# A change to a kernel

A Trainium2 kernel in raw Bass. Each change is traced through the code before it is run; then its result is given, and at the end why.

## The inputs

From the reference program:

~~~python
D_MODEL = 1024
BATCH = 1
SEQ = 256
DEPTH = 1
PLE_DIM = 256
HEAD_DIM = 64
D_MIX = D_MODEL
SB_HEADS = D_MIX // 2 // HEAD_DIM
RET_HEADS = D_MIX // 2 // HEAD_DIM
SB_WIDTH = SB_HEADS * HEAD_DIM
RET_WIDTH = RET_HEADS * HEAD_DIM
D_IN = 3 * SB_WIDTH + 4 * RET_WIDTH
Q_BLOCK = 128
RET_CHUNK = 128
ROPE_BASE = 10000.0
N_EXPERTS = 32
TOP_K = 4
D_EXPERT = D_MODEL
SWIGLU_LIMIT = 7.0
SWIGLU_ALPHA = 1.702
MOE_BLOCK = 128
EPS = 1e-6
GRID_W = 64
N_Q_HEADS = 8
N_KV_HEADS = 2
Q_PER_KV = N_Q_HEADS // N_KV_HEADS
ATTN_WIDTH = N_Q_HEADS * HEAD_DIM
KV_WIDTH = N_KV_HEADS * HEAD_DIM
ROPE_THETA = 10000.0
AXIAL_DIM = HEAD_DIM // 2
SSD_D_INNER = D_MODEL
SSD_HEADDIM = 64
SSD_HEADS = SSD_D_INNER // SSD_HEADDIM
SSD_GROUPS = 2
SSD_HEADS_PER_GROUP = SSD_HEADS // SSD_GROUPS
SSD_STATE = 128
CONV_K = 5
CHUNK = 128
CONV_CH = SSD_D_INNER + 2 * SSD_GROUPS * SSD_STATE
N_BRANCH = 2
D_FF = ((8 * D_MODEL // 3 + 255) // 256) * 256
D_IN_PROJ = sum(IN_SPLITS)
def setup_inputs(seed=0):
    out = dict(first_inputs(seed))
    for name, value in second_inputs(seed + 1).items():
        if name != "x":
            out[name + "_2"] = value
    return out
def setup_inputs(seed=0):
    import zlib
    import numpy as np
    out = dict(_drawn_inputs(seed))
    spreads = {}
    factors = {'sb_q_gain': 2.984,
     'b_up_gate': 4.549,
     'b_down': 5.169,
     'g_ple_norm': 8.0,
     'q_norm_2': 8.0,
     'k_norm_2': 8.0,
     'conv_b_2': 2.752}
    for name, (base, spread) in spreads.items():
        noise = np.random.default_rng([zlib.crc32(name.encode()), seed]).standard_normal(out[name].shape)
        drawn = base * np.exp(spread * noise) if base else spread * noise
        out[name] = __import__('jax').numpy.asarray(drawn.astype(out[name].dtype))
    for name, factor in factors.items():
        out[name] = (out[name] * factor).astype(out[name].dtype)
    return out
~~~

## The kernel

This version passes the check below. Parts that the changes do not touch are left out, as marked.

~~~python
from contextlib import ExitStack
import numpy as np
import concourse.bass as bass
from concourse import mybir
F32 = mybir.dt.float32
F32R = mybir.dt.float32r
I32 = mybir.dt.int32
U32 = mybir.dt.uint32
ALU = mybir.AluOpType
ACT = mybir.ActivationFunctionType
AX = mybir.AxisListType
P = 128
T = 256
NTB = T // P
D = 1024
KC = D // P
HD = 64
# ... lines 18 to 63 left out
B_GG = 10 * HD
# ... lines 65 to 69 left out
NBC = B_DSK + SSDH
# ... lines 71 to 108 left out
def build_program(nc, a, out):
# ... lines 110 to 131 left out
    piece("ple_proj", a["w_ple_proj"][0], 2, D)
# ... lines 133 to 136 left out
    piece("kv", w_in2[:, 512:768], KC, 256)
# ... lines 138 to 147 left out
    for j in range(FC // 2):
        piece(("ffn_down", j), a["w_down_2"][0][256 * j:256 * (j + 1), :], 2, D)
# ... lines 150 to 158 left out
        before = sum(1 for k in keys if raw_slot(k) == s and number[k] <= number[key])
# ... lines 160 to 162 left out
    with ExitStack() as ctx:
        def sb(name, cols, dt=F32, parts=P):
            return ctx.enter_context(nc.sbuf_tensor(name, [parts, cols], dt))
        sems = {}
# ... lines 167 to 180 stand in the diff
            sems[n] = ctx.enter_context(nc.semaphore(n))
        landed = [ctx.enter_context(nc.semaphore(f"landed{s}")) for s in range(RING)]
        ring = sb("ring", RING * SLOT)
        cst = sb("cst", NCST)
        bc = sb("bc", NBC)
        arena = sb("arena", 22 * 1024)
        vecT = sb("vecT", NVEC)
        stat = sb("stat", 128)
# ... lines 189 to 192 left out
        PS = ctx.enter_context(nc.psum_tensor("PS", [P, 8, 512], F32))
# ... lines 194 to 202 left out
        def area(at, n, parts=P):
            return arena[0:parts, at:at + n]
        def t3(ap, b):
            return ap.rearrange("p (b n) -> p b n", b=b)
        def banks(b, n):
            return PS[:, b:b + n, :].rearrange("p b n -> p (b n)")
        def parts_at(name, byte, cols):
            return nc.alloc_sbuf_tensor_at(name, [P, cols], F32R, offset=byte)[:, :]
        def pair(name, at_high, at_low, cols):
            return (parts_at(name + "_h", arena_byte + 4 * at_high, cols), parts_at(name + "_l", arena_byte + 4 * at_low, cols))
        X = area(0, 2048)
        XN = area(2048, 2048)
        XNT = pair("XNT", 4096, 6144, 2048)
        PR = [area(8192 + 1024 * g, 1024) for g in range(NSEG)]
        QKT = [area(15360, 1024), area(16384, 1024), PR[3], PR[4]]
        YT = pair("YT", 17408, 8192, 2048)
# ... lines 219 to 228 left out
        XNH, XNL = pair("XNS", 8192, 10240, 2048)
# ... lines 230 to 245 left out
        LGT = area(20544, 256, E)
        flag_f = area(20800, 100, 1)
        PIN = area(20992, 512)
        PT = pair("PT", 21504, 22016, 512)
# ... lines 250 to 256 stand in the diff
        ROTT = area(3584, 512)
        SQ2 = area(16432, 1280)
        ROTQ, ROTK = area(14384, 1024), area(15920, 512)
        QT = area(16432, 1024)
        KT = area(17456, 512)
        DT, ADT, CUM, CUMX, DTA = (area(17968 + 64 * j, 64) for j in range(5))
# ... lines 263 to 273 stand in the diff
        XDT = [area(13360 + 512 * j, 512) for j in range(2)]
        XOFF = [area(6144 + 512 * j, 512) for j in range(4)]
        Y = area(4096, 2048)
        NY = area(8192, 2048)
        N1P = area(14384, 1024)
        ACTT = pair("ACTT", 8192, 8192 + FC * 256, FC * 256)
# ... lines 280 to 284 left out
        HIGH = [parts_at(f"w_high{i}", ring_byte + 4 * SLOT * (RAW + i), SLOT) for i in range(BUF)]
        LOW = [parts_at(f"w_low{i}", ring_byte + 4 * SLOT * i, SLOT) for i in range(RAW)]
# ... lines 287 to 298 left out
            def link(ins):
                n[0] += 1
                ins.then_inc(sem(name), 1)
                eng.wait_ge(sem(name), n[0])
            return link, n
        def pairs_of(ap, tb):
            return ap[:, tb * D:(tb + 1) * D].rearrange("p (j n k) -> p j k n", j=KC // 2, k=2)
        def feature_pairs(ap, tb):
            return ap[:, tb * D:(tb + 1) * D].rearrange("p (j k n) -> p j k n", j=KC // 2, k=2)
        def block_part(ap, b):
            tb, h = divmod(b, 2)
            return ap.rearrange("p (c b n) -> p b c n", c=KC, b=NTB)[:, tb, 4 * h:4 * h + 4]
        def bcast(ap, mid):
            return ap.unsqueeze(1).to_broadcast([ap.shape[0], mid, ap.shape[1]])
        def spread_last(ap, n):
            return ap.unsqueeze(2).to_broadcast([ap.shape[0], ap.shape[1], n])
# ... lines 315 to 323 left out
        GAINS = [(B_GG, "ret_gn_gain"), (B_GB, "ret_gn_bias"), (B_RT, "b_router"), (B_DTB, "dt_bias_f_2"), (B_DTB + SSDH, "dt_bias_b_2"),
# ... lines 325 to 334 left out
        def _(sp):
# ... lines 336 to 345 left out
            for tb in range(NTB):
                sp.dma_start(X[:, tb * D:(tb + 1) * D], a["x"][0, tb * P:(tb + 1) * P, :]).then_inc(sem(("x_in0", "x_in1")[tb]), 16)
            for key in keys[:3]:
                load(key)
            sp.dma_start(pos_i[:, :], a["positions"].to_broadcast([P, T])).then_inc(sem("gains"), 16)
# ... lines 351 to 353 left out
            for at, name in GAINS:
                n = a[name].shape[1]
                sp.dma_start(bc[:, at:at + n], a[name].to_broadcast([P, n])).then_inc(sem("consts_late"), 16)
# ... lines 357 to 414 left out
            for n, (rows, at, cols) in enumerate(((0, 0, D), (P, D, D // 2), (P, D + D // 2, D // 2))):
                sp.wait_ge(sem("done"), n + 1)
                sp.dma_start(out[0, rows:rows + P, at % D:at % D + cols], X[:, at:at + cols]).then_inc(sem("out_stored"), 16)
            sp.wait_ge(sem("out_stored"), 3 * 16)
        @block.tensor
        def _(pe):
            def arrived(key):
                pe.wait_ge(sem("w_low"), number[key] + 1)
# ... lines 423 to 428 left out
            def norm_5_rows(tb):
                for c in range(KC):
                    ins = nc.tensor.transpose(PS[:, NORM_BANK[5] + c // 2, (c % 2) * 256 + tb * P:(c % 2) * 256 + (tb + 1) * P],
                                              t3(XN, 2)[:, tb, c * P:(c + 1) * P], ident)
                    if tb == 1 and c % 2:
                        ins.then_inc(sem("xnT_ps"), 1)
# ... lines 435 to 450 left out
            def half_transposes(src, bank, sem_name):
                for c in range(4):
                    for tb in range(NTB):
                        ins = nc.tensor.transpose(PS[:, bank + c // 2, (c % 2) * 256 + tb * P:(c % 2) * 256 + (tb + 1) * P],
                                                  t3(src, 2)[:, tb, c * P:(c + 1) * P], ident)
                ins.then_inc(sem(sem_name), 1)
# ... lines 457 to 488 left out
            def pair_group(tag, g, lhs, bank_of, first_rows=False):
                for tb in range(NTB):
                    for h in range(2):
# ... lines 492 to 495 left out
                        elif h == 1 and first_rows:
                            ins.then_inc(sem("first_rows"), 1)
            def half_group(tag, g, half, lhs, bank_of, first=0, last=7, first_rows=False, between=None):
                key = (tag, g, half) if half is not None else (tag, g)
                arrived(key)
                for tb in range(NTB):
                    ins = group_rows(key, lhs, half or 0, tb, bank_of(tb), first, last)
                    if tb == 0 and first_rows:
                        ins.then_inc(sem("first_rows"), 1)
# ... lines 505 to 546 left out
            def seg(g, half, between=None):
# ... lines 548 to 550 left out
                if half == 0 and at == 6:
                    pe.wait_ge(sem("proj_sb"), 5)
                half_group("in", g, half, XNT, lambda tb: 2 * (at % 2) + tb, between=between)
            def sb_z(b):
                if b == 0:
                    pe.wait_ge(sem("qkT"), 4)
                else:
                    pe.wait_ge(sem("sb_z_read"), b)
# ... lines 559 to 618 left out
            pe.wait_ge(sem("proj_sb"), 5)
# ... lines 620 to 624 left out
            def ret_scores(h):
                if h >= 4:
                    pe.wait_ge(sem("ret_w"), h - 3)
                elif h == 0:
                    pe.wait_ge(sem("proj_sb"), 6)
                elif h == 2:
                    pe.wait_ge(sem("sb_z_read"), 4)
# ... lines 632 to 652 left out
            pe.wait_ge(sem("proj_sb"), NSEG)
# ... lines 654 to 821 left out
            takes("xnT", 8, True)
# ... lines 823 to 834 left out
            for tb in range(NTB):
# ... lines 836 to 839 left out
                if tb == 0:
                    ins.then_inc(sem("first_rows"), 1)
            ins.then_inc(sem("w_used"), 1)
            norm_T(3)
            takes("xnT", 12, True)
# ... lines 845 to 862 left out
            token_rows("kv", 3, 256)
            def gates(i):
                g, half = divmod(i, 2)
                if half == 0:
                    if g == 0:
                        pe.wait_ge(sem("conv"), CC)
                    else:
                        pe.wait_ge(sem("gate2"), g)
                half_group("gates", g, half, XNT, lambda tb: 6 + tb)
            def scores(u):
                tb, h0 = u // 2, 4 * (u % 2)
                if u >= 1:
                    pe.wait_ge(sem("p_exp"), 4 * u)
                for i in range(4):
                    h = h0 + i
                    r = 64 * (h % 2)
                    ins = nc.tensor.matmul(PS[:, i % 2, (i // 2) * 256:(i // 2) * 256 + 256],
                                           t3(QT, 4)[r:r + 64, h // 2, tb * P:(tb + 1) * P],
# ... lines 881 to 900 stand in the diff
            for src, bank in ((QN, 4), (QSW, 0)):
                for c in range(4):
                    for tb in range(NTB):
                        ins = nc.tensor.transpose(PS[:, bank + c // 2, (c % 2) * 256 + tb * P:(c % 2) * 256 + (tb + 1) * P],
                                                  t3(src, 2)[:, tb, c * P:(c + 1) * P], ident)
            ins.then_inc(sem("qk2T_ps"), 1)
            pe.wait_ge(sem("qk2"), 2)
            for src, bank in ((KD, 2), (KSW, 3)):
                for kv in range(2):
                    for tb in range(NTB):
                        ins = nc.tensor.transpose(PS[:, bank, kv * 256 + tb * P:kv * 256 + (tb + 1) * P],
                                                  t3(src, 2)[:, tb, kv * P:(kv + 1) * P], ident)
            ins.then_inc(sem("qk2T_ps"), 1)
            gates(2), gates(3)
            pe.wait_ge(sem("qk2T"), 2)
# ... lines 916 to 923 left out
            pe.wait_ge(sem("pT2"), 4)
# ... lines 925 to 929 left out
            pe.wait_ge(sem("gate2"), 4)
# ... lines 931 to 951 left out
            def across_chunks(g):
                pe.wait_ge(sem("across"), 2 * g + 2)
                if g:
                    pe.wait_ge(sem("across"), 6)
                cbm = CBM[:, g * 768:(g + 1) * 768]
# ... lines 957 to 966 stand in the diff
                    g, half = divmod(FILL.index(v), 2)
# ... lines 968 to 975 stand in the diff
                if v in (5, 7):
                    across_chunks((v - 5) // 2)
            pe.wait_ge(sem("e_exp"), len(UNITS))
            half_group("attn_proj", 0, None, ATTT, lambda tb: 4 + tb, last=3)
            pe.wait_ge(sem("across"), 8)
            half_group("attn_proj", 1, None, ATTT, lambda tb: 6 + tb, last=3)
            norm_T(4)
            takes("xnT", 16, True)
            pe.wait_ge(sem("attn_out"), 2)
            pair_group("ssd_proj", 0, XNT, lambda tb: 4 + 2 * tb)
            pair_group("ssd_proj", 1, XNT, lambda tb: 5 + 2 * tb, first_rows=True)
# ... lines 987 to 989 left out
            pair_group("out2", 1, XNT, lambda tb: 5 + 2 * tb, first_rows=True)
            keep_busy(0, 2)
            pe.wait_ge(sem("xn"), 11)
            norm_5_rows(0)
            keep_busy(4, 4)
            pe.wait_ge(sem("xn"), 12)
            norm_5_rows(1)
            takes("xnT", 20)
# ... lines 998 to 1017 left out
            for tb in range(NTB):
                for n in range(2):
# ... lines 1020 to 1023 left out
                    if (tb, n) != (0, 0):
                        ins.then_inc(sem("first_rows"), 1)
        @block.scalar
        def _(act):
# ... lines 1028 to 1031 left out
            for at, name in RET_ROWS:
                act.dma_start(bc[0:1, at:at + HD], a[name]).then_inc(sem("gains"), 16)
            def later_gains():
# ... lines 1035 to 1043 left out
                for at, name in GATED_ROWS:
                    act.dma_start(bc[0:1, at:at + HD], a[name]).then_inc(sem("vecs"), 16)
# ... lines 1046 to 1057 left out
            def split(m):
                key = keys[m]
                act.wait_ge(landed[raw_slot(key)], landed_by(key))
                nc.scalar.activation(HIGH[m % BUF][:, 0:size(key)], slot(raw_slot(key))[:, 0:size(key)], ACT.Copy).then_inc(sem("w_high"), 1)
            def load_table(func):
                link(nc.scalar.activation(stat[:, 122:123], eps, func))
            def square(tb, ready, src=X, scratch=XN):
# ... lines 1065 to 1070 left out
                nc.scalar.activation(stat[:, 2 + tb:3 + tb], stat[:, tb:tb + 1], ACT.Sqrt, scale=1.0 / D,
                                     bias=eps).then_inc(sem("rms"), 1)
# ... lines 1073 to 1076 left out
            def norm_evac(i, gain, banks_of=range(4)):
                for b in banks_of:
                    act.wait_ge(sem("xnT_ps"), 4 * i + b + 1)
# ... lines 1080 to 1082 left out
                    ins.then_inc(sem("xnT_high"), 1)
            def block_evac(i, gain):
                for tb in range(NTB):
                    for h in range(2):
                        act.wait_ge(sem("xnT_ps"), 4 * i + 2 * tb + h + 1)
# ... lines 1088 to 1091 left out
                        ins.then_inc(sem("xnT_high"), 1)
            def head_sd(i, n, at=0):
                act.wait_ge(sem("head_sq"), i)
                nc.scalar.activation(stat[:, 32 + at:32 + at + n], stat[:, 8 + at:8 + at + n], ACT.Sqrt, scale=1.0 / HD, bias=eps).then_inc(sem("head_sd"), 1)
            def group_out(at):
# ... lines 1097 to 1100 left out
                nc.scalar.activation(dst, banks(2 * (at % 2), 2), func).then_inc(sem("proj_sb"), 1)
# ... lines 1102 to 1125 left out
            for b in range(4):
# ... lines 1127 to 1135 left out
                nc.scalar.activation(YT[0][:, b * 256:(b + 1) * 256], PS[:, 6, 0:256], ACT.Copy).then_inc(sem("yt_high"), 1)
# ... lines 1137 to 1148 left out
            for b in range(2):
                act.wait_ge(sem("ybT_ps"), b + 1)
                nc.scalar.activation(YT[0][:, 1024 + b * 512:1536 + b * 512], PS[:, 6 + b, :], ACT.Copy).then_inc(sem("ybT_high"), 1)
            act.wait_ge(sem("late_in"), LATE_IN)
            nc.scalar.activation(BUP, BUR, ACT.Copy).then_inc(sem("bias_high"), 1)
# ... lines 1154 to 1157 left out
            for tb in range(NTB):
                act.wait_ge(sem("xn"), 2 + tb + 1)
                nc.scalar.activation(feature_pairs(XNH, tb), pairs_of(X, tb), ACT.Copy, scale=stat[:, 6 + tb:7 + tb]).then_inc(sem("xn_high"), 1)
                if tb == 0:
                    act.wait_ge(sem("w_used"), place["router"] + 1)
                    nc.scalar.activation(LGT, PS[0:E, 3, 0:256], ACT.Copy).then_inc(sem("logitT"), 1)
# ... lines 1164 to 1170 left out
            nc.scalar.activation(SPT[64:64 + E, :], PS[64:64 + E, 7, 0:256], ACT.Copy).then_inc(sem("gT"), 1)
# ... lines 1172 to 1176 left out
            with act.Fori(0, E) as e:
                sigmoid("glu", "sig", e + 1)
                act.wait_ge(sem("spread"), e + 1)
                nc.scalar.activation(SPT, PS[:, 7, 0:256], ACT.Copy).then_inc(sem("sT_slots"), 1)
                act.wait_ge(sem("hT_ps"), e + 1)
                nc.scalar.activation(HTS, PS[:, 6, :], ACT.Copy).then_inc(sem("hT"), 1)
            with act.If(any_more > 0):
                with act.Fori(0, PASSES - 1) as p:
                    with act.Fori(0, E) as e:
                        more = act.value_load(flag_i[0:1, bass.ds(p * E + e, 1)])
                        with act.If(more > 0):
                            t = p * E + e
                            act.wait_ge(sem("ov_gathered"), t * 2 + 2)
                            nc.scalar.activation(SPT, PS[:, 7, 0:256], ACT.Copy).then_inc(sem("sT_slots"), 1)
# ... lines 1191 to 1193 left out
                            nc.scalar.activation(HTS, PS[:, 6, :], ACT.Copy).then_inc(sem("ov_hT"), 1)
# ... lines 1195 to 1216 left out
            nc.scalar.activation(PT[0], PS[:, 6, :], ACT.Copy).then_inc(sem("pT_high"), 1)
            split_to(number[("ple_gate", 1, 1)] + 3)
            act.wait_ge(sem("w_used"), place[("ple_gate", 1, 1)] + 1)
            for tb in range(NTB):
                act.wait_ge(sem("xn"), 2 * 2 + tb + 1)
                nc.scalar.activation(SG[:, tb * D:(tb + 1) * D], banks(2 * tb, 2), ACT.Sigmoid,
# ... lines 1223 to 1236 left out
            head_sd(6, 16)
            split_to(number["dt"] + 3)
            act.wait_ge(sem("w_used"), place["dt"] + 1)
            nc.scalar.activation(DTT, PS[0:32, 7, 0:256], ACT.Copy).then_inc(sem("dtT"), 1)
            for c in range(6):
                split_to(number[("xbc", c)] + 3)
                if c == 0:
# ... lines 1244 to 1247 left out
                    nc.scalar.activation(AEX, bc[:, B_ALOG:B_ALOG + 32], ACT.Exp).then_inc(sem("a_exp"), 1)
            conv_silu(10)
            split_to(number["kv"] + 3)
            act.wait_ge(sem("w_used"), place["kv"] + 1)
            kv = PS[:, 3, :].rearrange("p (b n) -> p b n", b=2)
            link(nc.scalar.activation(t3(SQ2[:, 1024:1280], 2), kv[:, :, 0:P], ACT.Square))
            nc.scalar.activation(t3(VV, 2), kv[:, :, P:256], ACT.Copy).then_inc(sem("kv_sb"), 1)
            conv_silu(2)
            head_sd(7, 4, 16)
            gates4 = GATES.rearrange("p (b n) -> p b n", b=2)
            def gate_out(u):
                act.wait_ge(sem("w_used"), place[("gates", u, 1)] + 1)
                nc.scalar.activation(gates4[:, :, u * 512:(u + 1) * 512], PS[:, 6:8, :], ACT.Sigmoid).then_inc(sem("gate2"), 1)
            for u in range(2):
                split_to(number[("gates", u, 0)] + 3)
# ... lines 1263 to 1268 stand in the diff
                    at = 60 + 4 * u + 2 * (i % 2) + i // 2
# ... lines 1270 to 1275 stand in the diff
                act.wait_ge(sem("pT2_ps"), u + 1)
                nc.scalar.activation(PTS, banks(2, 2), ACT.Copy).then_inc(sem("pT2"), 1)
# ... lines 1278 to 1292 stand in the diff
                    nc.scalar.activation(z4[:, :, g * 512:(g + 1) * 512], PS[:, 6:8, :], ACT.Silu).then_inc(sem("z_sb"), 1)
                if v in FILL:
# ... lines 1295 to 1304 stand in the diff
                nc.scalar.activation(block_part(XNT[0], b), PS[:, b, :].rearrange("p (c n) -> p c n", c=4), ACT.Copy).then_inc(sem("mixT_high"), 1)
            act.dma_start(N2P, a["norm2_post_2"].to_broadcast([P, D])).then_inc(sem("post2_in"), 16)
            def square_half(src, n, scratch):
                if n == 0:
                    link(nc.scalar.activation(scratch, src, ACT.Square, accum_out=stat[:, 1:2]))
                    return nc.scalar.activation(S_FIRST, stat[:, 1:2], ACT.Copy, scale=1.0 / D, bias=EPS)
                return nc.scalar.activation(scratch, src, ACT.Square, accum_out=S_REST)
            def root_of_halves():
                return nc.scalar.activation(stat[:, 3:4], S_REST, ACT.Sqrt, scale=1.0 / D, bias=S_FIRST)
            def post_first(i, rows):
                load_table(ACT.Sqrt)
                act.wait_ge(sem("first_rows"), rows)
                nc.scalar.activation(SQP, banks(4, 2), ACT.Square, accum_out=stat[:, 0:1]).then_inc(sem("post_sd"), 1)
                act.wait_ge(sem("post_sd"), 5 * i + 1)
                nc.scalar.activation(stat[:, 2:3], stat[:, 0:1], ACT.Sqrt, scale=1.0 / D, bias=eps).then_inc(sem("post_sd"), 1)
# ... lines 1320 to 1333 left out
            link(square_half(X[:, D:D + 512], 0, XN[:, D:D + 512]))
            act.wait_ge(sem("x4"), 3)
            link(square_half(X[:, D + 512:2 * D], 1, XN[:, D + 512:2 * D]))
            root_of_halves().then_inc(sem("rms"), 1)
# ... lines 1338 to 1347 left out
            act.wait_ge(sem("first_rows"), 6)
            post_bank6()
            act.wait_ge(sem("first_rows"), 7)
            post_bank7(1)
        @block.vector
        def _(dve):
# ... lines 1354 to 1356 left out
            def norm(i, src=X, dst=XN):
                for tb in range(NTB):
                    dve.wait_ge(sem("rms"), 2 * i + tb + 1)
                    link(V.reciprocal(stat[:, 6 + tb:7 + tb], stat[:, 2 + tb:3 + tb]))
                    ts(dst[:, tb * D:(tb + 1) * D], src[:, tb * D:(tb + 1) * D], stat[:, 6 + tb:7 + tb], None, ALU.mult).then_inc(sem("xn"), 1)
            def low(out, value, high):
                return tt(out, value, high.bitcast(F32), ALU.subtract)
            def norm_evac(i, gain, banks_of=range(4)):
                for b in banks_of:
                    dve.wait_ge(sem("xnT_high"), 4 * i + b + 1)
# ... lines 1367 to 1370 left out
                    ins.then_inc(sem("xnT"), 1)
            def block_evac(i, gain):
                for tb in range(NTB):
                    for h in range(2):
                        dve.wait_ge(sem("xnT_high"), 4 * i + 2 * tb + h + 1)
# ... lines 1376 to 1379 left out
                        ins.then_inc(sem("xnT"), 1)
            n_head = [0]
            def head_squares(src, n, tmp):
                link(tt(tmp, src, src, ALU.mult))
                n_head[0] += 1
                V.reduce_sum(stat[:, 8:8 + n], tmp.rearrange("p (h d) -> p h d", d=HD), AX.X).then_inc(sem("head_sq"), 1)
            def head_scale(src, n, gains):
                dve.wait_ge(sem("head_sd"), n_head[0])
# ... lines 1388 to 1406 left out
            def first_low(m):
                dve.wait_ge(sem("w_high"), m + 1)
                at = slice(SLOT // 2, SLOT)
                low(LOW[raw_slot(keys[m])][:, at], slot(raw_slot(keys[m]))[:, at], HIGH[m % BUF][:, at]).then_inc(sem("first_low"), 1)
# ... lines 1411 to 1427 left out
            def heads(ap):
                return ap.rearrange("p (h d) -> p h d", d=HD)
            def qk_scale(n, dst, swap=None):
                dve.wait_ge(sem("proj_sb"), n + 1)
                dve.wait_ge(sem("qk_scaled"), n)
                n_head[0] += 1
                V.reduce_sum(stat[:, 8:24], heads(TMP), AX.X).then_inc(sem("head_sq"), 1)
                dve.wait_ge(sem("head_sd"), n_head[0])
# ... lines 1436 to 1463 left out
            ts(QKT[0], banks(4, 2), gains1[:, 4:5], None, ALU.mult).then_inc(sem("qkT"), 1)
            dve.wait_ge(sem("qkT_ps"), 6)
            ts(QKT[1], banks(6, 2), gains1[:, 5:6], None, ALU.mult).then_inc(sem("qkT"), 1)
            z, tail = PS[:, 4:6, 0:384], PS[:, 6:8, 0:384]
            t0, t1 = (t3(x, 2) for x in SBT[:2])
            def yt_low(b):
                dve.wait_ge(sem("yt_high"), b + 1)
                cols = slice(b * 256, (b + 1) * 256)
                low(YT[1][:, cols], PS[:, 6, 0:256], YT[0][:, cols]).then_inc(sem("yt"), 1)
            for b in range(4):
# ... lines 1474 to 1476 left out
                stt(t3_, z, 0.0, t0, ALU.min, ALU.subtract).then_inc(sem("sb_z_read"), 1)
                if b:
                    yt_low(b - 1)
                dve.wait_ge(sem("sb_z_read"), b + 1)
# ... lines 1481 to 1491 left out
            dve.wait_ge(sem("proj_sb"), NSEG)
# ... lines 1493 to 1502 left out
            V.reduce_sum(stat[:, 8:24], heads(TMP), AX.X).then_inc(sem("head_sq"), 1)
            dve.wait_ge(sem("head_sd"), n_head[0])
# ... lines 1505 to 1508 left out
            for b in range(2):
                dve.wait_ge(sem("ybT_high"), b + 1)
                cols = slice(1024 + b * 512, 1536 + b * 512)
                low(YT[1][:, cols], PS[:, 6 + b, :], YT[0][:, cols]).then_inc(sem("ybT"), 1)
            dve.wait_ge(sem("bias_high"), 1)
            for at in (32, 96):
                low(BUP[at:at + E, :], BUR[at:at + E, :], BUP[at:at + E, :]).then_inc(sem("bias_low"), 1)
            for tb, (name, n) in enumerate((("first_rows", 1), ("w_used", place[("out", 1, 1)] + 1))):
                dve.wait_ge(sem(name), n)
                x = X[:, tb * D:(tb + 1) * D]
                tt(x, x, banks(2 * tb, 2), ALU.add).then_inc(sem("x1"), 1)
# ... lines 1520 to 1524 left out
            for tb in range(NTB):
                dve.wait_ge(sem("rms"), 2 + tb + 1)
                V.reciprocal(stat[:, 6 + tb:7 + tb], stat[:, 2 + tb:3 + tb]).then_inc(sem("xn"), 1)
# ... lines 1528 to 1535 left out
            dve.wait_ge(sem("xn"), 4)
# ... lines 1537 to 1562 left out
            tt(g3[:, :, 0:E], t3(EXM, 2), spread_last(stat[:, 8:10], E), ALU.mult).then_inc(sem("gates"), 1)
# ... lines 1564 to 1585 left out
            def group_round_out(x, q, bank=6):
                tt(x[:, q * 512:(q + 1) * 512].rearrange("p (c s) -> p c s", c=2), PS[:, bank, :].rearrange("p (c s) -> p c s", c=2),
                   spread_last(gain_pairs[:, 2 * q:2 * q + 2], 256), ALU.mult).then_inc(sem("x_slots"), 1)
            def gathered_out(sig):
                tt(XG[0][:, 0:512].rearrange("p (c s) -> p c s", c=KC), PS[:, 6, :].rearrange("p (c s) -> p c s", c=KC),
                   spread_last(gain_pairs, CAP), ALU.mult).then_inc(sem(sig), 1)
# ... lines 1592 to 1668 left out
            for tb in range(NTB):
                dve.wait_ge(sem("scattered"), E + tb + 1)
                x = X[:, tb * D:(tb + 1) * D]
                tt(x, x, banks(2 * tb, 2), ALU.add).then_inc(sem("x2"), 1)
            dve.wait_ge(sem("x2"), 2)
            block_evac(2, V_PLE)
            for tb in range(NTB):
                dve.wait_ge(sem("rms"), 2 * 2 + tb + 1)
                V.reciprocal(stat[:, 6 + tb:7 + tb], stat[:, 2 + tb:3 + tb]).then_inc(sem("xn"), 1)
            dve.wait_ge(sem("pT_high"), 1)
            low(PT[1], PS[:, 6, :], PT[0]).then_inc(sem("pT"), 1)
# ... lines 1680 to 1688 left out
            def conv(pair):
                dve.wait_ge(sem("w_used"), place[("xbc", pair)] + 1)
                last = {}
                for k in (2, 0, 1, 3, 4):
                    for c in (2 * pair, 2 * pair + 1):
                        w = vecT[:, V_CW + k * CC + c:V_CW + k * CC + c + 1]
                        u = PS[:, XBC_BANK[pair], (c % 2) * 256:(c % 2 + 1) * 256]
# ... lines 1696 to 1709 left out
            V.reduce_sum(stat[:, 8:24], heads(SQ2[:, 0:1024]), AX.X).then_inc(sem("head_sq"), 1)
            dve.wait_ge(sem("head_sd"), n_head[0])
            link(V.reciprocal(stat[:, 8:24], stat[:, 32:48]))
            q = PS[:, 0:2, :].rearrange("p b (h d) -> p (b h) d", d=HD)
            tt(heads(QN), q, spread_last(stat[:, 8:24], HD), ALU.mult)
            def swapped(out, x, scale, n):
                o, x = (y.rearrange("p h (i b j) -> p h i b j", i=2, b=2) for y in (out, x))
                s = scale.unsqueeze(2).unsqueeze(3).to_broadcast([P, n, 2, 16])
# ... lines 1718 to 1720 left out
            swapped(heads(QSW), q, stat[:, 8:24], 16).then_inc(sem("qk2"), 1)
            dve.wait_ge(sem("dt_ps"), 1)
            tt(t3(DT, 2), PS[:, 7, 256:320].rearrange("p (b n) -> p b n", b=2), bcast(bc[:, B_DTB:B_DTB + 32], 2), ALU.add).then_inc(sem("dt_abs"), 1)
# ... lines 1724 to 1737 left out
            V.reduce_sum(stat[:, 24:28], heads(SQ2[:, 1024:1280]), AX.X).then_inc(sem("head_sq"), 1)
            dve.wait_ge(sem("head_sd"), n_head[0])
            link(V.reciprocal(stat[:, 24:28], stat[:, 48:52]))
            for tb in range(NTB):
                k = PS[:, 3, tb * 256:tb * 256 + P].rearrange("p (h d) -> p h d", d=HD)
                s = stat[:, 24 + 2 * tb:26 + 2 * tb]
                for c in range(2):
                    kd, ks = (x[:, tb * 256:(tb + 1) * 256].rearrange("p (h c d) -> p h c d", h=2, c=2)[:, :, c, :] for x in (KD, KSW))
                    tt(kd, k, spread_last(s, HD), ALU.mult)
                    ins = swapped(ks, k, s, 2)
            ins.then_inc(sem("qk2"), 1)
            dt, adt, xs = t3(DT, 2), t3(ADT, 2), t3(XS, 2)
            def segments(v):
# ... lines 1751 to 1753 left out
                for d, mask in ((0, C_LE), (1, C_GE)):
                    ins = tt(UNIT[v % 3][:, d * 512:(d + 1) * 512].rearrange("p (i n) -> p i n", i=4), bcast(cc(mask), 4),
                             spread_last(adt[:, c, d * 16 + 4 * q:d * 16 + 4 * q + 4], P), ALU.mult)
# ... lines 1757 to 1759 left out
            def rotated(out, tmp, banks_of, n, at):
                link(stt(t3(tmp, n), t3(banks_of[1], n), gains2[:, at + 1:at + 2], bcast(ROTT[:, T:2 * T], n), ALU.mult, ALU.mult))
                link(stt(t3(out, n), t3(banks_of[0], n), gains2[:, at:at + 1], bcast(ROTT[:, 0:T], n), ALU.mult, ALU.mult))
                tt(out, out, tmp, ALU.add).then_inc(sem("qk2T"), 1)
            dve.wait_ge(sem("qk2T_ps"), 1)
            rotated(QT, ROTQ, (banks(4, 2), banks(0, 2)), 4, 0)
# ... lines 1766 to 1779 stand in the diff
                    dve.wait_ge(sem("xs"), 1)
                if v >= 2:
                    dve.wait_ge(sem("y_ssd"), v - 1)
                for d in range(2):
                    tt(XDT[v % 2][:, d * 256:(d + 1) * 256].rearrange("p (i n) -> p i n", i=4), heads(xs[:, c, 256 * q:256 * q + 256]),
                             spread_last(dt[:, c, d * 16 + 4 * q:d * 16 + 4 * q + 4], HD), ALU.mult)
# ... lines 1786 to 1792 left out
            def across_x():
# ... lines 1794 to 1796 left out
                for g in range(2):
                    for d in range(2):
                        tt(heads(XOFF[2 * g + d]), heads(xs[:, d, g * 512:(g + 1) * 512]),
                           spread_last(t3(CUMX, 2)[:, d, d * 16 + 8 * g:d * 16 + 8 * g + 8], HD), ALU.mult).then_inc(sem("across"), 1)
            def across_out(g):
                dve.wait_ge(sem("cb_ps"), g + 2)
                for d in range(2):
                    tt(heads(t3(Y, 2)[:, 1 - d, g * 512:(g + 1) * 512]), heads(PS[:, 6 + d, :]),
                       spread_last(t3(CUM, 2)[:, 1 - d, d * 16 + 8 * g:d * 16 + 8 * g + 8], HD), ALU.mult).then_inc(sem("across"), 1)
# ... lines 1806 to 1814 left out
                tt(cbm[:, 512:640], ps[:, 384:512], cc(C_GE), ALU.mult)
                ins = V.tensor_copy(cbm[:, 640:768], ps[:, 256:384])
            ins.then_inc(sem("cb"), 1)
            dve.wait_ge(sem("cb"), 1)
# ... lines 1819 to 1827 stand in the diff
                    segments(v + 2)
                if v == 4:
                    across_x()
            across_out(0)
            across_out(1)
            dve.wait_ge(sem("across"), 8)
            link(tt(XS.rearrange("p (b h d) -> p b h d", b=2, d=HD), XS.rearrange("p (b h d) -> p b h d", b=2, d=HD),
                    bc[:, B_DSK:B_DSK + SSDH].unsqueeze(1).unsqueeze(3).to_broadcast([P, 2, SSDH, HD]), ALU.mult))
            link(tt(Y, Y, XS, ALU.add))
            dve.wait_ge(sem("y_ssd"), len(UNITS))
            for tb in range(NTB):
                y = Y[:, tb * D:(tb + 1) * D]
                link(tt(y, y, banks(2 * tb, 2), ALU.add))
                tt(y, y, Z[:, tb * D:(tb + 1) * D], ALU.mult).then_inc(sem("y_mul"), 1)
            dve.wait_ge(sem("y_mul"), 2)
            norm(4, Y, NY)
            for g in range(2):
                dve.wait_ge(sem("w_used"), place[("attn_proj", g)] + 1)
                part = g4[:, :, g * 512:(g + 1) * 512]
                tt(part, part, PS[:, 4 + 2 * g:6 + 2 * g, :], ALU.mult).then_inc(sem("attn_out"), 1)
            dve.wait_ge(sem("attn_out"), 2)
            block_evac(4, V_SSD)
            for tb, (name, n) in enumerate((("first_rows", 3), ("w_used", place[("ssd_proj", 1, 1)] + 1))):
                dve.wait_ge(sem(name), n)
                mix = XN[:, tb * D:(tb + 1) * D]
                link(tt(mix, banks(4 + 2 * tb, 2), g4[:, tb, D:2 * D], ALU.mult))
                tt(mix, mix, g4[:, tb, 0:D], ALU.add).then_inc(sem("mixed"), 1)
            for b in range(4):
                dve.wait_ge(sem("mixT_high"), b + 1)
                low(block_part(XNT[1], b), PS[:, b, :].rearrange("p (c n) -> p c n", c=4), block_part(XNT[0], b)).then_inc(sem("mixT"), 1)
            def post_first(i, gain, signal):
                dve.wait_ge(sem("post_sd"), 5 * i + 1)
                link(tt(banks(4, 2), banks(4, 2), gain, ALU.mult))
                dve.wait_ge(sem("post_sd"), 5 * i + 2)
                link(V.reciprocal(stat[:, 6:7], stat[:, 2:3]))
                stt(X[:, 0:D], banks(4, 2), stat[:, 6:7], X[:, 0:D], ALU.mult, ALU.add).then_inc(sem(signal), 1)
# ... lines 1864 to 1866 left out
            def post_second(i, gain, signal):
                link(post_gain(i, gain, 1))
                dve.wait_ge(sem("post_sd"), 5 * i + 5)
                link(V.reciprocal(stat[:, 7:8], stat[:, 3:4]))
                for n in range(2):
                    cols = slice(D + 512 * n, D + 512 * n + 512)
                    stt(X[:, cols], PS[:, 6 + n, :], stat[:, 7:8], X[:, cols], ALU.mult, ALU.add).then_inc(sem(signal), 1)
            def norm_block(i, tb, count):
                dve.wait_ge(sem("rms"), 2 * i + tb + 1)
                if count:
                    dve.wait_ge(sem("x4"), count)
                link(V.reciprocal(stat[:, 6 + tb:7 + tb], stat[:, 2 + tb:3 + tb]))
                ts(XN[:, tb * D:(tb + 1) * D], X[:, tb * D:(tb + 1) * D], stat[:, 6 + tb:7 + tb], None, ALU.mult).then_inc(sem("xn"), 1)
            dve.wait_ge(sem("post1_in"), 16)
            post_first(0, N1P, "x4")
            link(post_gain(0, N1P, 0))
            norm_block(5, 0, 1)
            post_second(0, N1P, "x4")
            norm_block(5, 1, 3)
            norm_evac(5, V_N2)
            for j in range(FC // 2):
# ... lines 1888 to 1892 left out
                low(ACTT[1][:, cols], prod, ACTT[0][:, cols]).then_inc(sem("ffn_act"), 1)
# ... lines 1894 to 1898 left out
        def _(pool):
            for m, key in enumerate(keys):
                pool.wait_ge(sem("w_high"), m + 1)
# ... lines 1902 to 1906 left out
                ins.then_inc(sem("w_low"), 1)
# ... lines 1908 to 1928 left out
~~~

## The check

Each version is built for the chip and then run in the instruction-level simulator with its race detector on. The run must end, and the outputs must be finite and agree with the reference within bounds. A version can fail by a data race, a semaphore race, a deadlock, NaN or inf, wrong values, a read of memory that it has not written, or a refusal by the build. The simulator fills memory that was never written with NaN and refuses most reads of bytes that still belong to an earlier tile.

## Change 1, to the kernel above

~~~diff
--- before.py
+++ after.py
@@ -167,14 +167,14 @@
         def sem(name):
             return sems[name]
         names = ("consts consts_late vecs gains x_in0 x_in1 late_in post2_in w_used dve_step act_step vecT_ps vecT "
-                 "rms xn xnT_ps xnT_high xnT w_high w_low yt_high ybT_high pT_high attT_high attn_out first_rows sb_z_read proj_sb head_sq head_sd "
+                 "rms xn xnT_ps xnT_high xnT w_high w_low yt_high ybT_high pT_high attT_high p_norm attn_out first_rows sb_z_read proj_sb head_sq head_sd "
                  "qkT_ps qkT sb_z first_low sb_l sb_m sb_tail sb_t sb_e sb_pv yt trig_r trig "
                  "qk_scaled ret_s ret_w ret_y yb ybT_ps ybT x1 "
                  "logitT logit_ps neg_max ex mask pos_ps flags gates gT_ps gT "
                  "xn_high xn_low bias_high bias_low onehot weighted sel gathered spread x_slots glu sig h_done hT_ps hT sT_slots y_slots scattered "
                  "ov_onehot ov_gathered ov_x ov_glu ov_sig ov_h ov_hT_ps ov_hT ov_y pass_end "
                  "x2 pT_ps pT ple_gate x3 dtT dt_ps dt_abs dt_sp a_exp adt cum_ps cum_done kv_sb q_sb conv silu_c "
-                 "qk2 qk2T_ps qk2T s_ps s_max p_exp pT2_ps pT2 o_ps att attT_ps attT gate2 "
+                 "qk2 qk2T_ps qk2T s_ps s_max p_exp pT2_ps pT2 o_ps attT gate2 "
                  "xs_ps xs cb_ps cb z_sb segments e_ps e_exp w_ssd y_ssd across y_mul mixed mixT_ps mixT_high mixT post1_in "
                  "post_sd x4 silu_f ffn_act out_stored done").split()
         for n in names:
@@ -250,7 +250,7 @@
         SG = area(8192, 2048)
         XBT = area(11312, CC * 256).rearrange("p (c n) -> p c n", c=CC)
         QN = area(14384, 1024)
-        VV = area(15664, 256)
+        VV = bc[:, B_GG:B_GG + 256]
         KD = area(15920, 512)
         QSW = area(2048, 1024)
         KSW = area(3072, 512)
@@ -263,11 +263,10 @@
         AEX = area(17968 + 64 * 5, 32)
         PE_ = area(2048, 1024)
         PTS = area(3072, 1024)
-        ATT = area(14384, 1024)
-        ATTT = pair("ATTT", 2048, 3072, 1024)
+        ATTT = pair("ATTT", 14384, 15408, 1024)
         GATES = area(18432, 4096)
         DTT = area(18432, 256, 2 * SSDH)
-        Z = area(14384, 2048)
+        Z = area(2048, 2048)
         CBM = area(16432, 1536)
         XS = area(11312, 2048)
         UNIT = [area(8192 + 1024 * j, 1024) for j in range(3)]
@@ -881,20 +880,22 @@
                                            t3(KT, 2)[r:r + 64, h // 4, :], start=True, stop=True)
                 ins.then_inc(sem("s_ps"), 1)
             def p_transposes(u):
-                pe.wait_ge(sem("p_exp"), 4 * (u + 1))
+                pe.wait_ge(sem("p_norm"), u + 1)
                 for i in range(4):
                     for kb in range(2):
-                        ins = nc.tensor.transpose(PS[:, 2 + i // 2, (i % 2) * 256 + kb * P:(i % 2) * 256 + (kb + 1) * P],
+                        ins = nc.tensor.transpose(PS[:, 2 + i % 2, kb * 256 + (i // 2) * P:kb * 256 + (i // 2 + 1) * P],
                                                   t3(PE_, 4)[:, i, kb * P:(kb + 1) * P], ident)
                 ins.then_inc(sem("pT2_ps"), 1)
             def attend(u):
-                tb, h0 = u // 2, 4 * (u % 2)
+                tb, kv = divmod(u, 2)
                 pe.wait_ge(sem("pT2"), u + 1)
-                for i in range(4):
-                    h = h0 + i
-                    for kb in range(2):
-                        ins = nc.tensor.matmul(PS[:, 4 + tb, h * HD:(h + 1) * HD], t3(PTS, 4)[:, i, kb * P:(kb + 1) * P],
-                                               t3(VV, 2)[:, kb, (h // 4) * HD:(h // 4 + 1) * HD], start=kb == 0, stop=kb == 1)
+                if tb:
+                    pe.wait_ge(sem("attT"), u - 1)
+                for kb in range(2):
+                    for odd in range(2):
+                        ins = nc.tensor.matmul(PS[64 * odd:64 * odd + 64, 4 + kv, 0:256],
+                                               t3(VV, 2)[:, kb, kv * HD:(kv + 1) * HD], PTS[:, odd * 512 + kb * 256:odd * 512 + (kb + 1) * 256],
+                                               start=kb == 0, stop=kb == 1)
                 ins.then_inc(sem("o_ps"), 1)
             gates(0), gates(1)
             pe.wait_ge(sem("qk2"), 1)
@@ -957,10 +958,9 @@
                 for d in range(2):
                     ins = nc.tensor.matmul(PS[:, 6 + d, :], cbm[:, 640 * d:640 * d + P], XOFF[2 * g + d], start=True, stop=True)
                 ins.then_inc(sem("cb_ps"), 1)
-            pe.wait_ge(sem("att"), 1)
+            pe.wait_ge(sem("attT"), 4)
             exponents(0), exponents(1)
             pe.wait_ge(sem("xs"), 1)
-            half_transposes(ATT, 0, "attT_ps")
             pe.wait_ge(sem("cb"), 1)
             for v in range(len(UNITS)):
                 if v in FILL:
@@ -968,8 +968,6 @@
                     if (g, half) == (1, 0):
                         pe.wait_ge(sem("z_sb"), 1)
                     half_group("z", g, half, XNT, lambda tb: 6 + tb)
-                if v == 0:
-                    pe.wait_ge(sem("attT"), 1)
                 within_chunk(v)
                 if v + 2 < len(UNITS):
                     exponents(v + 2)
@@ -1263,6 +1261,12 @@
                 gate_out(u)
                 split_to(number[("gates", u, 1)] + 3)
             act.wait_ge(sem("cum_done"), 1)
+            def att_high(u):
+                tb, kv = divmod(u, 2)
+                act.wait_ge(sem("o_ps"), u + 1)
+                out = ATTT[0].rearrange("p (c b n) -> p b c n", c=4, b=NTB)[:, tb, 2 * kv:2 * kv + 2]
+                nc.scalar.activation(out, PS[:, 4 + kv, 0:256].rearrange("p (c n) -> p c n", c=2),
+                                     ACT.Copy).then_inc(sem("attT_high"), 1)
             for u in range(4):
                 act.wait_ge(sem("s_max"), u + 1)
                 for i in range(4):
@@ -1270,6 +1274,8 @@
                     nc.scalar.activation(t3(PE_, 4)[:, i, :], PS[:, i % 2, (i // 2) * 256:(i // 2) * 256 + 256], ACT.Exp,
                                          scale=HD ** -0.5, bias=stat[:, at:at + 1],
                                          accum_out=stat[:, 80 + 4 * u + i:81 + 4 * u + i]).then_inc(sem("p_exp"), 1)
+                if u:
+                    att_high(u - 1)
                 if u == 3:
                     nc.scalar.activation(CUM, CUM, ACT.Exp).then_inc(sem("cum_done"), 1)
                     nc.scalar.activation(CUMX, CUMX, ACT.Exp).then_inc(sem("cum_done"), 1)
@@ -1278,15 +1284,13 @@
                 if u in (1, 3):
                     gate_out(2 + u // 2)
                 split_to(number[("gates", 2 + u // 2, u % 2)] + 3)
+            att_high(3)
             act.wait_ge(sem("xs_ps"), 1)
             nc.scalar.activation(XS, banks(0, 4), ACT.Copy).then_inc(sem("xs"), 1)
             z4 = t3(Z, 2)
             for v in range(len(UNITS)):
                 act.wait_ge(sem("e_ps"), v + 1)
                 nc.scalar.activation(UNIT[v % 3][:, 0:512], PS[:, 4 + v % 2, :], ACT.Exp).then_inc(sem("e_exp"), 1)
-                if v == 0:
-                    act.wait_ge(sem("attT_ps"), 1)
-                    nc.scalar.activation(ATTT[0], banks(0, 2), ACT.Copy).then_inc(sem("attT_high"), 1)
                 if v - 1 in (FILL[1], FILL[3]):
                     g = FILL.index(v - 1) // 2
                     act.wait_ge(sem("w_used"), place[("z", g, 1)] + 1)
@@ -1295,10 +1299,10 @@
                     split_to(number[("z", 0, 0)] + FILL.index(v) + 3)
             split_to(number[("attn_proj", 0)] + 3)
             norm(4, "y_mul", Y, NY)
-            act.dma_start(N1P, a["norm1_post_2"].to_broadcast([P, D])).then_inc(sem("post1_in"), 16)
             split_to(number[("attn_proj", 1)] + 3)
             act.wait_ge(sem("xn"), 2 * 4 + 2)
             block_evac(4, V_SSD)
+            act.dma_start(N1P, a["norm1_post_2"].to_broadcast([P, D])).then_inc(sem("post1_in"), 16)
             split_to(number[("ssd_proj", 1, 1)] + 2)
             for b in range(4):
                 act.wait_ge(sem("mixT_ps"), b + 1)
@@ -1766,14 +1770,22 @@
             dve.wait_ge(sem("qk2T_ps"), 2)
             rotated(KT, ROTK, (PS[:, 2, :], PS[:, 3, :]), 2, 2)
             segments(2)
+            def att_low(u):
+                tb, kv = divmod(u, 2)
+                dve.wait_ge(sem("attT_high"), u + 1)
+                high, out = (x.rearrange("p (c b n) -> p b c n", c=4, b=NTB)[:, tb, 2 * kv:2 * kv + 2] for x in ATTT)
+                low(out, PS[:, 4 + kv, 0:256].rearrange("p (c n) -> p c n", c=2), high).then_inc(sem("attT"), 1)
             for u in range(4):
                 dve.wait_ge(sem("s_ps"), u + 1)
                 link(V.reduce_max(stat[:, 102:106], PS[:, 0:2, :].rearrange("p b (i n) -> p (b i) n", i=2), AX.X))
                 ts(stat[:, 60 + 4 * u:64 + 4 * u], stat[:, 102:106], -(HD ** -0.5), None, ALU.mult).then_inc(sem("s_max"), 1)
-            dve.wait_ge(sem("p_exp"), 16)
-            link(V.reciprocal(stat[:, 80:96], stat[:, 80:96]))
-            dve.wait_ge(sem("o_ps"), 4)
-            tt(heads(ATT), PS[:, 4:6, :].rearrange("p b (h d) -> p (b h) d", d=HD), spread_last(stat[:, 80:96], HD), ALU.mult).then_inc(sem("att"), 1)
+                sums = stat[:, 80 + 4 * u:84 + 4 * u]
+                dve.wait_ge(sem("p_exp"), 4 * (u + 1))
+                link(V.reciprocal(sums, sums))
+                tt(t3(PE_, 4), t3(PE_, 4), spread_last(sums, 256), ALU.mult).then_inc(sem("p_norm"), 1)
+                if u:
+                    att_low(u - 1)
+            att_low(3)
             def scaled_x(v):
                 q, c = UNITS[v]
                 if v == 0:
@@ -1819,9 +1831,6 @@
             scaled_x(0)
             for v in range(len(UNITS)):
                 weights(v)
-                if v == 0:
-                    dve.wait_ge(sem("attT_high"), 1)
-                    low(ATTT[1], banks(0, 2), ATTT[0]).then_inc(sem("attT"), 1)
                 if v + 1 < len(UNITS):
                     scaled_x(v + 1)
                 if v and v + 2 < len(UNITS):
~~~

### Trace

1. The hunks in order.
 - Semaphore list: `p_norm` comes in; `att` and `attT_ps` go.
 - `VV` moves from arena 15664..15920 to `bc[:, B_GG:B_GG + 256]`.
 - `ATT` goes. `ATTT` moves from 2048/3072 to 14384/15408, 1024 columns each. `Z` moves from 14384..16432 to 2048..4096.
 - PE: `p_transposes` waits on `p_norm` and lays heads out as bank 2 + i%2, column kb*256 + (i//2)*128. `attend` writes transposed outputs to bank 4+kv, partitions 64*odd.., and waits on `attT` for tb=1.
 - PE: `exponents(0)` now follows `attT` 4; the `ATT` transposes and the `attT` wait at v=0 go.
 - ACT: `att_high(u)` comes in, inside the loop and after it; the banks 0-1 copy at v=0 goes; the `N1P` DMA moves behind `block_evac(4)`.
 - DVE: each unit's reciprocal, PE_ scaling and `att_low`; the old final scaling and the v=0 low part go.

2. Shapes of `attend`. For u=0: tb=0, kv=0. The stationary `t3(VV, 2)[:, kb, 0:64]` is [128, 64] and the moving PTS slice is [128, 256], so the product is [64, 256], matching `PS[64 * odd:64 * odd + 64, 4 + kv, 0:256]`. Output starts 0 and 64 are legal column tile starts. Both inputs are F32 in SBUF.

3. Does the head order survive? Head i sits in `PE_` slot i. Its transpose for kb goes to bank 2 + i%2, column kb*256 + (i//2)*128. `PTS` copies banks 2-3 flat, so odd=1, kb=1 is columns 768..1024: heads 1 and 3. The result has feature d of head 4*kv+i at partition 64*(i%2)+d, chunk i//2. Global feature (4*kv+i)*64+d lies in chunk 2*kv+i//2 at that partition. `att_high` writes chunks `2 * kv:2 * kv + 2` at block tb of a "(c b n)" layout, and the old transposes wrote c*256+tb*128, the same layout. For u=3 the target is chunks 2-3, tb=1, which agrees.

4. Do the two accumulations in one bank disturb each other? The order is kb0/odd0, kb0/odd1, kb1/odd0, kb1/odd1, and the second start falls while the first group is open. By the Trainium skill on PSUM, a start clears bits only in the bank times the quadrants written. Odd=0 writes quadrants 0-1 and odd=1 writes quadrants 2-3, so the first group's bits stay set.

5. Normalisation. `accum_out` of head i goes to stat 80+4u+i, and `sums` is 80+4u..84+4u. `spread_last(sums, 256)` is [P,4,256] against `t3(PE_, 4)`, so slot i meets sum i. DVE first waits `p_exp` 4(u+1), and the reciprocal is linked. The scale lands before the transposes instead of after the product; since 1/sum belongs to the query row, the value is equal.

6. `PE_` and `PTS` reuse. May exps of u+1 overwrite PE_ while it is read? ACT waits `pT2_ps` u+1 in trip u before its `PTS` copy, hence before exps of u+1; that signal follows PE's reads, which follow `p_norm`. The `PTS` copy of trip u overwrites what `attend(u-1)` reads; ACT has already run `att_high(u-1)`, which waits `o_ps` u. Both close on printed waits. Banks 2-3: transposes of u wait `p_norm` u+1, which needs exps of u, issued behind the `PTS` copy of u-1 on strict-FIFO ACT.

7. Banks 4 and 5. `attend(2)` rewrites bank 4 and waits `attT` 1, raised by `att_low(0)`, which itself waited for `attT_high` 1; both readers are finished. `attend(3)` waits `attT` 2 for bank 5 likewise. While ACT reads bank 4 for unit 0, `attend(1)` writes bank 5. The earlier reads of banks 4-5 by `rotated` end at `qk2T` 1, and PE waits for `qk2T` 2. `exponents(0)` reuses bank 4 only after `attT` 4.

8. Can the waits form a cycle? ACT trip 1 runs four exps, then `att_high(0)` on `o_ps` 1; `attend(0)` needs `pT2` 1 from trip 0. DVE trip 1 needs `s_ps` 2 and `p_exp` 8, both before ACT stops at `att_high(0)`; then it raises `p_norm` 2 and runs `att_low(0)`. `attend(2)` needs `attT` 1 from trip 1, and `attend(3)` needs `attT` 2 from trip 2, where `att_high(1)` needs only `o_ps` 2. Last: `att_high(3)` needs `o_ps` 4, `att_low(3)` follows, then PE's `attT` 4. ACT sits at `att_high(3)` before the XS copy, and PE waits for `xs` only after `attT` 4. The loop calling these PE functions is left out, as is the exact interleaving of the gates. ACT now waits `o_ps` u before later splits, and gates weights are split three pieces ahead. No printed line closes a cycle.

9. `ATTT` at 14384..16432. Who held it? `QN` and `ROTQ` (14384..15408), `KD` and `ROTK` (15920..16432). The PE transposes of QN and KD precede `qk2T_ps`, and the `rotated` temporaries end at `qk2T` 2. Unit 0's `o_ps` comes after both. `XDT[1]` ends at 13360+1024 = 14384 and `XBT` at 11312+3072 = 14384; `CBM` starts at 16432. No overlap. `attn_proj` reads after PE's `attT` 4.

10. `Z` at 2048..4096. It covers PE_ and PTS. ACT writes it after `e_ps`, which PE raises behind `attT` 4, so transposes and products are complete. The next user of this range is `XN` as `mix`, written by DVE after its own reads of Z and after `attn_out` 2. `norm(4, "y_mul", Y, NY)` passes NY to `norm`, whose ACT body is left out; `square` takes a scratch argument defaulting to XN, and the same call stood before.

11. `N1P` at 14384 would hit `ATTT[0]` while `attn_proj` reads. `block_evac(4)` waits `xnT_ps` up to 20, from PE transposes issued after both projections. The skill says matmuls start and complete in program order, so the DMA issue follows those reads. DVE's `post1_in` wait comes much later, and `block_evac` does not depend on it.

12. `VV` in `bc`. The old contents are the retention gains, loaded by the `GAINS` DMAs. The lines giving `B_GB` and the gain's width are left out; RET_WIDTH is 512, but a width of 64 would let VV reach `B_DSK`, read late by DVE. The rows of width HD are loaded through other lists, so `ret_gn_gain` is more plausibly the 512-wide vector, leaving 256 columns inside it. Their use belongs to the earlier layer. ACT writes VV under that name before `pT2`, which `attend` waits for.

13. Removed waits. The v=0 `attT` wait covered banks 0-1 holding the old transposes; these no longer exist, and `xs` 1 still guards those banks from `within_chunk`. DVE's dropped `o_ps` 4 is implied by `attT_high` 4. No printed line still names `att`, `attT_ps` or `ATT`.

14. Weighing. No fault follows from the printed lines. The riskiest new access is `attend(2)` rewriting bank 4, closed by `pe.wait_ge(sem("attT"), u - 1)`. What remains open is the width behind `B_GG` and the hidden PE loop. The forecast is that the version should pass.

Verdict before the run: it passes the check (chance of passing: 80 in 100).

### Result

The version passed the check. It also gave the right result on a Trainium2 chip.

## Why change 1 passed

A near version failed with a data race:

~~~text
PsumBankConflict: PSUM bank conflict (core 0): PE WRITE(PS) and the earlier DVE READ(PS) both use PSUM bank 4, partitions 0-31, and nothing orders them: the earlier instruction is DVE instruction #642 and engine PE is only synchronized with DVE instructions through #641.
Prior Instruction I-7051 : DVE TensorTensor wait:S[attT_high]>=1 out=[dt.float32r@ATTT_l_63_set:[[1024, 128], [256, 2], [1, 128]]] in=[dt.float32@PS_set+2048:[[4096, 128], [1, 256]], dt.float32@ATTT_h_62_set:[[1024, 128], [256, 2], [1, 128]]] op=AluOpType.subtract  update:S[attT]++1
[cut]
~~~

From that version to this one:

~~~diff
--- before.py
+++ after.py
@@ -890,7 +890,9 @@
                 tb, kv = divmod(u, 2)
                 pe.wait_ge(sem("pT2"), u + 1)
+                if tb:
+                    pe.wait_ge(sem("attT"), u - 1)
                 for kb in range(2):
                     for odd in range(2):
-                        ins = nc.tensor.matmul(PS[64 * odd:64 * odd + 64, 4 + tb, kv * 256:(kv + 1) * 256],
+                        ins = nc.tensor.matmul(PS[64 * odd:64 * odd + 64, 4 + kv, 0:256],
                                                t3(VV, 2)[:, kb, kv * HD:(kv + 1) * HD], PTS[:, odd * 512 + kb * 256:odd * 512 + (kb + 1) * 256],
                                                start=kb == 0, stop=kb == 1)
@@ -1264,5 +1266,5 @@
                 act.wait_ge(sem("o_ps"), u + 1)
                 out = ATTT[0].rearrange("p (c b n) -> p b c n", c=4, b=NTB)[:, tb, 2 * kv:2 * kv + 2]
-                nc.scalar.activation(out, PS[:, 4 + tb, kv * 256:(kv + 1) * 256].rearrange("p (c n) -> p c n", c=2),
+                nc.scalar.activation(out, PS[:, 4 + kv, 0:256].rearrange("p (c n) -> p c n", c=2),
                                      ACT.Copy).then_inc(sem("attT_high"), 1)
             for u in range(4):
@@ -1773,5 +1775,5 @@
                 dve.wait_ge(sem("attT_high"), u + 1)
                 high, out = (x.rearrange("p (c b n) -> p b c n", c=4, b=NTB)[:, tb, 2 * kv:2 * kv + 2] for x in ATTT)
-                low(out, PS[:, 4 + tb, kv * 256:(kv + 1) * 256].rearrange("p (c n) -> p c n", c=2), high).then_inc(sem("attT"), 1)
+                low(out, PS[:, 4 + kv, 0:256].rearrange("p (c n) -> p c n", c=2), high).then_inc(sem("attT"), 1)
             for u in range(4):
                 dve.wait_ge(sem("s_ps"), u + 1)
~~~

The easiest place to break is a PSUM bank that PE writes for one unit while DVE still drains another. The Trainium skill's PSUM page says two engines collide on the same bank and quadrant even at disjoint columns; the message applies the same rule.

The near version used `4 + tb` with columns `kv * 256`, so units 0 and 1 shared bank 4. The message shows DVE #642 waiting `S[attT_high]>=1` and reading `PS_set+2048`, bank 4: `att_low(0)`. PE knows DVE only through #641, likely the `p_norm` multiply just before it. The unnamed PE write is likely `attend(1)`, whose `pT2` wait leads back to that multiply and no further.

Here `PS[64 * odd:64 * odd + 64, 4 + kv, 0:256]` sends unit 1 to bank 5, and bank 4 returns only at unit 2. There `pe.wait_ge(sem("attT"), u - 1)` waits for `attT` 1, raised by `att_low(0)`, which itself follows `att_high(0)`. Unit 3 waits for 2 in the same way. The kernel before the change wrote `4 + tb` safely because DVE read both banks once, after `o_ps` 4.

Either half alone (the bank choice or the wait) is not run.

The trace in hindsight. The forecast was right. Step 7 decided it: it places `attend(1)` in bank 5 while bank 4 is drained, and it traces `attT` 1 and 2 back to finished readers. Step 14 credits the wait only, though the pair that likely raced in the near version, `att_low(0)` and `attend(1)`, is parted by the bank choice already in step 7.

One sentence of step 7 is false: ACT does not read bank 4 for unit 0 while `attend(1)` writes. ACT runs `att_high(0)` before the `PTS` copy that raises `pT2` 2, so that read is over when `attend(1)` starts, and only DVE's `att_low(0)` can still be reading bank 4. The verdict does not rest on that sentence. Step 12 guessed the width behind `B_GG`, step 8 left the hidden PE loop open, and step 10 left the body of ACT's `norm` unseen. The passing run settles those doubts for this version in the simulator, and the chip also gave the right result.

To carry over. When a PSUM result that was read once after all units is instead drained unit by unit, check that the next unit writes another bank or first waits for the last reader of this one, since disjoint columns of one bank and quadrant still collide when nothing orders them. Then check that the wait before a bank is reused counts its last reader.
